# A change to a kernel

A Trainium2 kernel in raw Bass. Each change is traced through the code before it is run; then its result is given, and at the end why.

## The inputs

From the reference program:

~~~python
D_MODEL = 1024
BATCH = 1
SEQ = 256
DEPTH = 1
N_MIXERS = 2
EPS = 1e-6
ATT_Q_HEADS = 16
ATT_KV_HEADS = 4
ATT_GROUP = ATT_Q_HEADS // ATT_KV_HEADS
ATT_HEAD_DIM = 64
WINDOW = 128
ATT_BLOCK = 128
REL_BUCKETS = 32
REL_MAX_DIST = 128
RET_HEADS = 4
RET_QK_DIM = D_MODEL // RET_HEADS
RET_V_DIM = 2 * RET_QK_DIM
RET_CHUNK = 128
ROPE_BASE = 10000.0
FFN_HIDDEN = -(-8 * D_MODEL // (3 * 256)) * 256
DEPTH_2 = 2
GRID_W = 64
CTX_LEN = 256
LN_EPS = 1e-5
HEAD_DIM = 64
N_HEADS_A = D_MODEL // (2 * HEAD_DIM)
V_DIM = 2 * HEAD_DIM
QK_W = N_HEADS_A * 2 * HEAD_DIM
V_W = N_HEADS_A * V_DIM
ATTN_OUT = V_W
ATTN_SCALE = HEAD_DIM ** -0.5
Q_BLOCK = 128
ROPE_AXIS_PAIRS = HEAD_DIM // 4
CHUNK = 128
SGU_GROUPS = 4
SGU_W = D_MODEL // 2
SGU_GC = SGU_W // SGU_GROUPS
AB_IN = 2 * QK_W + V_W + 2 * SGU_W
AB_OUT = ATTN_OUT + SGU_W
AB_SPLITS = [QK_W, 2 * QK_W, 2 * QK_W + V_W, 2 * QK_W + V_W + SGU_W]
POOL_WINDOWS = (2, 4, 8, 16)
N_POOL_GROUPS = len(POOL_WINDOWS)
P_HEADS = 8
def setup_inputs(seed=0):
    out = dict(first_inputs(seed))
    for name, value in second_inputs(seed + 1).items():
        if name != "x":
            out[name + "_2"] = value
    return out
def setup_inputs(seed=0):
    import zlib
    import numpy as np
    out = dict(_drawn_inputs(seed))
    spreads = {}
    factors = {'att_sink': 64.0,
     'mix_norm_pre': 3.535,
     'mix_norm_post': 2.702,
     'ffn_norm_post': 3.246,
     'ada_b_2': 2.995,
     'diff_lam_2': 5.476,
     'diff_norm_g_2': 23.652,
     'sgu_ln_g_2': 22.225,
     'sgu_ln_b_2': 45.488,
     'sgu_b_2': 7.431,
     'pool_scale_2': 4.878}
    for name, (base, spread) in spreads.items():
        noise = np.random.default_rng([zlib.crc32(name.encode()), seed]).standard_normal(out[name].shape)
        drawn = base * np.exp(spread * noise) if base else spread * noise
        out[name] = __import__('jax').numpy.asarray(drawn.astype(out[name].dtype))
    for name, factor in factors.items():
        out[name] = (out[name] * factor).astype(out[name].dtype)
    return out
~~~

## The kernel

This version passes the check below. Parts that the changes do not touch are left out, as marked.

~~~python
from contextlib import ExitStack
import numpy as np
import concourse.bass as bass
from concourse import mybir
F32 = mybir.dt.float32
F32R = mybir.dt.float32r
U32 = mybir.dt.uint32
I32 = mybir.dt.int32
ALU = mybir.AluOpType
ACT = mybir.ActivationFunctionType
X = mybir.AxisListType.X
D = 1024
EPS = 1e-6
LN_EPS = 1e-5
ALPHA = 4.0 ** 0.25
HID = 2816
NEG = -1e30
QKV, WO, FI, FO, IN, AO, END = 0, 6, 10, 32, 43, 59, 65
QKV_ORDER = [0, 1, 4, 5, 2, 3]
WIN_ORDER = [0, 4, 8, 1, 5, 9, 2, 6, 10, 3, 7, 11, 14, 15, 12, 13]
AO_ORDER = [0, 1, 2, 4, 5, 3]
MOD_SLICE = [0, 1, 2, 3, 3, 4, 5, 6, 7, 8]
RING = list(range(2, 11)) + [13, 14, 15]
EARLY = {0: [7, 8, 9, 10], 1: [6, 13, 14, 15]}
class Once:
    def __init__(self, e):
        self.e, self.seen = e, {}
    def wait_ge(self, sem, value):
        if self.seen.get(id(sem), 0) < value:
            self.e.wait_ge(sem, value)
            self.seen[id(sem)] = value
def vada(m):
    return m + 1 + min(max(m - 23, 0), 8)
def quarters(n):
    return 8 if IN <= n < AO and 4 <= WIN_ORDER[n - IN] < 12 else 4
def make_plan():
    plan = []
    P = lambda *t: plan.append(t)
    turn = [0]
    def bank(rot):
        turn[0] += 1
        return rot[turn[0] % len(rot)]
    def ada(*ms):
        for m in ms:
            P("lda", m)
            P("ada", m)
    def gemm(n, *banks):
        for q in range(quarters(n)):
            P("gq", n, q, *banks)
    def split(n):
        P("split", n, 0)
        P("split", n, 1)
    def mod(s, b):
        P("modp", s, b)
        P("mod", s, b)
    def xt(i, c, b):
        P("xp", i, c, b)
        P("xt", i, c, b)
        if c:
            P("xl", i, c - 1)
        if c == 7:
            P("xl", i, c)
    def row(w, h, b):
        if h == 0:
            P("rowv", w)
        else:
            P("rowp", w, h - 1, b)
            P("rowa", w, h - 1, b)
    low, first = (0, 1, 2), (0, 1, 2, 4, 5, 6, 7, 3)
    P("init")
    P("rms", 0)
    P("normed", 0)
    for c in range(8):
        if c < 7:
            P("xp", 0, c, first[c])
    ada(*range(6))
    P("bias")
    P("be")
    ada(6)
    P("small2")
    ada(7)
    P("ldw", 0)
    P("split", 0, 0)
    P("split", 0, 1)
    mod(0, 3)
    P("xp", 0, 7, 3)
    P("ldw", 1)
    P("g", 1)
    for c in range(8):
        P("xt", 0, c, first[c])
        if c:
            P("xl", 0, c - 1)
    P("xl", 0, 7)
    split(1)
    for n in range(3):
        P("ldw", n + 2)
        ada(8 + 2 * n)
        gemm(n, n)
        P("evac", n)
        split(n + 2)
        ada(9 + 2 * n)
    P("ldw", 5)
    for q in range(2):
        P("gq", 3, q, 4)
    fill = {0: [(3, 2), (3, 3)], 1: [(4, 0), (4, 1)], 2: [(4, 2), (4, 3)], 3: [(5, 0), (5, 1)], 4: [(5, 2), (5, 3)]}
    fill |= {9 + 4 * i + q: [(WO + i, q)] for i in range(3) for q in range(4)}
    halves = {1: (5, 0), 2: (5, 1), 3: (6, 0), 4: (6, 1), 5: (7, 0), 6: (7, 1), 13: (8, 0), 14: (8, 1), 17: (9, 0),
              18: (9, 1), 20: (10, 0), 21: (10, 1)}
    adas = {0: 14, 1: 15} | {m - 9: m for m in range(16, 24)}
    for n in range(22):
        if 0 <= n - 5 < 16:
            P("ao", n - 5)
        if 0 <= n - 4 < 16:
            P("at", n - 4)
        if n == 5:
            P("modp", 1, 7)
        elif n == 17:
            P("modp", 2, 0)
        for k, q in fill.get(n, []):
            P("gq", k, q, *([k if k > 3 else 4] if k < WO else []))
            if k < WO and q == 3:
                P("evac", k)
        if 0 <= n - 2 < 16:
            P("an", n - 2)
        if n in adas:
            ada(adas[n])
        if n in halves:
            if halves[n][0] > 5 and halves[n][1] == 0:
                P("ldw", halves[n][0])
            P("split", *halves[n])
        if 0 <= n - 5 < 16:
            P("aol", n - 5)
        if n == 6:
            P("mod", 1, 7)
        elif n == 18:
            P("mod", 2, 0)
            P("gc")
        if n < 16:
            P("as", n)
        if n >= 19:
            row(0, n - 19, 1)
    P("ldw", FI + 1)
    gemm(WO + 3)
    P("post", 0, 0)
    P("post", 0, 1)
    P("pre")
    P("g", 2)
    for c in range(8):
        xt(1, c, bank(low))
    split(FI + 1)
    at = {2 * k: 24 + k for k in range(8)} | {18: 32, 20: 33}
    for i in range(22):
        n = FI + i
        P("ldw", n + 2)
        if i < 3:
            row(1, i, 3)
        if i in at:
            ada(at[i])
        if i == 16:
            mod(3, 3)
            mod(4, 3)
        gemm(n, bank(low))
        P("evac", n)
        split(n + 2)
    P("s12")
    at = {0: [34], 1: [35], 2: [36], 3: [37], 4: [38], 5: [39], 8: [40, 41], 9: [42]}
    for i in range(11):
        n = FO + i
        P("ldw", n + 2)
        ada(*at.get(i, []))
        if i == 7:
            mod(5, 3)
        gemm(n)
        if i < 10:
            split(n + 2)
    P("post", 1, 0)
    P("post", 1, 1)
    P("ring3")
    P("ldctx")
    P("ldlam")
    for c in range(8):
        xt(2, c, 4 + c % 4)
    split(IN + 1)
    def products():
        group, rope, pend = 0, 0, None
        for i in range(16):
            n, tile = IN + i, WIN_ORDER[i]
            for q in range(quarters(n)):
                b = 6 + group % 2
                P("gq", n, q, b)
                if q in (2, 5) and pend is not None:
                    P("rope2", *pend)
                    pend = None
                if q == 3:
                    P("evac", n, b, rope)
                    if tile < 8:
                        pend = (rope, tile)
                        rope += 1
                    group += 1
                elif q == 7:
                    P("evc", n, b)
                    group += 1
                if q == quarters(n) - 1:
                    P("ldw", n + 2)
                    split(n + 2)
                yield
    steps = iter(range(43, 72))
    mods = {47: 6, 55: 7, 63: 8}
    due = []
    def step(b):
        if len(due) > 1:
            mod(due[0], b)
            due.clear()
        elif due:
            due.append(None)
            return
        m = next(steps, None)
        if m is not None:
            ada(m)
            if m in mods:
                due.append(mods[m])
    def turn_head(h, b):
        P("xp", 4, h, b)
        P("xt", 4, h, b)
        P("xl", 4, h)
    def part(i):
        n = AO + i
        for q in range(4):
            P("gq", n, q)
            yield
            if q == 3 and i < 4:
                P("ldw", n + 2)
                split(n + 2)
    def fillers():
        yield from products()
        for i in range(5):
            yield from part(i)
    g = fillers()
    for k in range(20):
        if k < 8:
            xt(3, k, k % 4)
        if k == 8:
            P("lam")
            P("gn8")
        if k % 5 == 4:
            step(5)
        next(g)
    norms = {(14, 2): 0, (15, 0): 1, (15, 4): 2, (16, 0): 3}
    gates = {(16, 3): 0, (16, 4): 1, (17, 1): 2, (17, 3): 3}
    places = (1, 2, 3, 4, 5, 6, 7, 8, 9, 10, 11, 13)
    units = range(16)
    for n in range(18):
        for k in range(5):
            if k == 0:
                if n - 2 in units:
                    P("do", n - 2)
            elif k == 1:
                if n in units:
                    P("ds", n)
                if n - 2 in units:
                    P("dc", n - 2)
            elif k == 2:
                if n - 1 in units:
                    P("dt", n - 1)
                if n in units:
                    P("dm", n)
                if n > 4 and n % 4 == 1:
                    P("hs", n // 4 - 1)
            elif k == 3:
                if n - 1 in units:
                    P("da", n - 1)
                if n in units:
                    P("de", n)
                if n > 4 and n % 4 == 1:
                    P("hq", n // 4 - 1)
                if n > 5 and n % 4 in (2, 3):
                    turn_head(2 * ((n - 6) // 4) + n % 4 - 2, 4 if n < 14 else 3)
            else:
                if n in units:
                    P("dn", n)
                if n > 4 and n % 4 == 1:
                    P("hs2", n // 4 - 1)
            if (n, k) in norms:
                P("gn", norms[n, k])
            if k == 4 and n != 14 or k == 0 and n in places:
                step(5 if n < 15 else 2)
            if n in (6, 7, 8) and k == 4:
                row(2, n - 6, 5)
            if (n, k) in gates:
                P("gate", gates[n, k], k % 2)
            if (n, k) == (17, 0):
                P("rowv", 3)
            if n == 17 and k in (2, 4):
                row(3, k // 2, k // 2 - 1)
            next(g)
    turn_head(6, 2)
    next(g)
    turn_head(7, 3)
    P("rowv", 4)
    next(g)
    row(4, 1, 0)
    next(g)
    row(4, 2, 1)
    next(g)
    P("fold", 0)
    P("sc", 0)
    for _ in g:
        pass
    for _ in part(5):
        pass
    high = (4, 5, 6)
    def column(ly, s4, i):
        b = 4 + i % 2
        pq, last = ("pq", ly, s4, i, 0, 256), ("pqe", ly, s4, i, 0, 256, b)
        return pq + (0, 4, b), pq + (4, 8, b), last
    def narrow(ly, t, s4, i, b):
        lo, hi = 128 * t, 128 * t + 128
        return ("pq", ly, s4, i, lo, hi, 0, 8, b), ("pqe", ly, s4, i, lo, hi, b)
    def ramp(ly):
        pieces = [("rt", ly, 0, 0, piece) for piece in range(1, 6)]
        if ly == 0:
            P("modp", 9, 2)
        P("tt", ly, 0)
        if ly == 0:
            P("mod", 9, 2)
        for i in range(2):
            plan.extend(narrow(ly, 0, 0, i, 4 + i))
        P("rt", ly, 0, 0, 0)
        if ly == 0:
            P("rn", 0, 1)
            P("rnb", 0, 1)
        plan.extend(pieces[:2])
        for i in range(2, 4):
            plan.extend(narrow(ly, 0, 0, i, 2 + i))
        P("rt", ly, 0, 1, 0)
        if ly == 0:
            P("tt", 0, 1)
            plan.extend(pieces[2:])
            for i in range(2):
                plan.extend(narrow(0, 0, 1, i, 4 + i))
            for i in range(4):
                plan.extend(narrow(0, 1, 0, i, 4 + i % 3))
        else:
            for c in range(8):
                P("grp", 1, c, c % 2)
            P("po", 1)
            plan.extend(pieces[2:])
        P("h", ly, 0)
        P("rt", ly, 0, 1, 1)
        P("rt", ly, 0, 1, 2)
        P("ldq", ly, 6)
        P("ldq", ly, 7)
    def rowsteps(w, b):
        yield [("rowv", w)]
        for q in range(2):
            yield [("rowp", w, q, b)]
            yield [("rowa", w, q, b)]
    def between(ly):
        for t in range(2):
            yield [("x", 2 * (2 * ly) + t)]
        if ly == 0:
            yield [("cols",)]
            for w in (5, 6, 7, 8):
                yield from rowsteps(w, 3)
        else:
            yield from rowsteps(9, 3)
        yield [("ldr", 2 * ly + 1)]
    def behind_peer(t):
        yield [("brn", t)]
        yield from ([], [])
        for half in range(2):
            yield [("btp", t, half)]
            yield [("bte", t, half)]
        yield []
        yield [("x", 2 + t)]
    def pool_in(t, s2, b):
        for q in range(2):
            yield [("pi", t, s2, q, b)]
            yield []
        yield [("pie", t, s2, b)]
    def rest(ly):
        if ly == 0:
            yield [("ldp", 0), ("ldp", 1)]
            yield from behind_peer(0)
            yield from pool_in(0, 0, 4)
        else:
            yield [("frn", 0)]
            yield [("x", 6), ("out", 0)]
    def beside(ly):
        at = [[] for _ in range(256)]
        for head in range(1, 16):
            t, h = divmod(head, 8)
            start, apart = {1: (-2, 1), 2: (16, 2)}.get(head, (16 * head - 20, 3))
            if head > 1:
                at[start - (2 if head < 4 else 6)].append(("rt", ly, t, h, 0))
            for piece in range(3 if head == 1 else 1, 6):
                at[start + apart * (piece - 1)].append(("rt", ly, t, h, piece))
            if t == 0 and h > 2:
                for q in range(2):
                    one, two, copy = column(ly, h // 2, 2 * (h % 2) + q)
                    late = 3 if head == 3 else 0
                    at[start - (13 if q else 20) + late].append(one)
                    at[start - (10 if q else 16) + late].append(two)
                    at[start - (7 if q else 12) + late].append(copy)
        columns = {16: (1, 1, 0), 24: (1, 1, 1)}
        if ly:
            at[3].append(("rn", 1, 1))
            at[4].append(("rnb", 1, 1))
            at[7].append(("tt", 1, 1))
            columns = {4: (0, 1, 0), 8: (0, 1, 1)} | {14 + 8 * i: (1, i // 4, i % 4) for i in range(6)}
        for j, (t, s4, i) in columns.items():
            products, copy = narrow(ly, t, s4, i, 6)
            at[j].append(products)
            at[j + 2].append(copy)
        at[30].append(("h", ly, 1))
        gaps = [j for j in range(49, 128) if j % 16 in (1, 4, 7, 9, 11, 13)]
        for j, what in zip(gaps, between(ly)):
            at[j] += what
        for j, what in zip(range(232, 256), rest(ly)):
            at[j] += what
        return at
    def experts(ly):
        at = beside(ly)
        for m in range(256):
            n = 256 * ly + m
            P("ga", n)
            P("dot", n)
            P("tail", n)
            plan.extend(at[m])
    def go(steps):
        for what in steps:
            plan.extend(what)
# ... lines 433 to 470 left out
def tenants(plan):
    last, count, where = {}, {}, {}
    rings = {"w": [0, 1, 2, 11, 12], "q": [0, 1], "p": [7, 8, 2, 3, 9, 10]}
    turn = {k: 0 for k in rings}
    used, held, gathers = {k: -1 for k in RING}, {}, 0
    final = {(a[0], a[1]): place for place, (kind, *a) in enumerate(plan) if kind == "pq"}
    for place, (kind, *a) in enumerate(plan):
# ... lines 478 to 503 left out
        own = (k, kind == "ga")
        where[name] = (k, count.get(own, 0), last.get(k))
        count[own] = count.get(own, 0) + 1
        last[k] = name
    return where
class Count:
    def __init__(self):
        self.n = 0
    def up(self):
        self.n += 1
        return self.n
NAME = {"xp": 3, "xt": 3, "mod": 2, "modp": 2, "gq": 3, "evac": 2, "rowp": 3, "rowa": 3, "pi": 4, "pie": 3, "band": 3, "grp": 3,
        "btp": 3, "bte": 3, "pqe": 5, "gate": 2}
class Places:
    def __init__(self, plan):
        self.at, count = {}, {}
        self.bank, self.ev, self.rs, self.rn = {}, {}, {}, {}
        self.tt_p, self.tt_a, self.tt_v = {}, {}, {}
        self.last_pq, self.pq_of, self.pqe_for, self.rope_part = {}, {}, {}, {}
        self.evc, self.dual, self.use, self.turned_by = {}, {}, {}, {}
        ev = rs = rn = tp = ta = tv = pq = 0
        uses, lows, halves = 0, 0, [0, 0]
        for kind, *a in plan:
            name = (kind, *a)[:NAME.get(kind, 9)]
            group = (kind, a[3]) if kind == "rt" else kind
            count[group] = count.get(group, 0) + 1
            self.at[name] = count[group]
            if kind == "gq" and len(a) > 2:
                self.bank[a[0]] = a[2]
# ... lines 533 to 539 left out
            if kind == "evc":
                ev += 1
                self.evc[a[0]] = ev
                self.dual[a[0]] = count[kind]
            if kind in ("xt", "gate"):
                uses += 1
# ... lines 546 to 576 left out
            if kind == "pqe":
                ly, s4, i, lo, hi, b = a
                for t in range(lo // 128, hi // 128):
                    self.pqe_for[ly, t, 2 * s4 + i // 2] = count[kind]
        w = {t: IN + i for i, t in enumerate(WIN_ORDER)}
        self.ev_g, self.ev_u = self.ev[w[15]], [self.ev[w[12]], self.ev[w[13]]]
        self.keys, self.values = [self.evc[w[4 + p]] for p in range(4)], [self.evc[w[8 + p]] for p in range(4)]
    def __call__(self, *name):
        return self.at[name]
    @staticmethod
    def on_dve(kind, t, half):
        return half == 1 and t == (0 if kind == "tt" else 1)
def build(nc, I, out):
    ctx = ExitStack()
    with ctx:
        BASE = 16512
# ... lines 593 to 595 left out
        def at(name, kb, shape, dt=F32):
            return nc.alloc_sbuf_tensor_at(name, shape, dt, offset=BASE + int(kb * 1024))
        small_at = [52 * 1024]
        def sb(name, shape, dt=F32):
            n = 4 * int(np.prod(shape[1:]))
            o = small_at[0]
            small_at[0] += (n + 31) // 32 * 32
            assert small_at[0] <= 60 * 1024
            return nc.alloc_sbuf_tensor_at(name, shape, dt, offset=BASE + o)
        def sem(name):
            return ctx.enter_context(nc.semaphore(name))
        XS = at("XS", 0, [128, 2, D])
        H = at("H", 8, [128, 2, D])
        R = [at(f"R{i}", 16 + 4 * i, [128, D]) for i in range(6)]
        CP = at("CP", 40, [128, 912])
        ident, cosT, sinT = CP[:, 0:128], CP[:, 128:384], CP[:, 384:640]
        rotM, iota, flip = CP[:, 640:768], CP[:, 768:784], CP[:, 784:912]
        ACC = at("ACC", 44, [128, 2048])
        junk = at("junk", 60, [128, 1024])[:, :]
        XH, XL = at("XH", 64, [128, 8, 256], F32R), at("XL", 72, [128, 8, 256], F32R)
        WH = [at(f"WH{i}", 104 + 16 * i, [128, 2048], F32R) for i in range(2)]
        WL = [at(f"WL{i}", 112 + 16 * i, [128, 2048], F32R) for i in range(2)]
        XT = at("XT", 204, [128, 3, 256])
        QT, KT, VV = at("QT", 136, [128, 8, 256]), at("KT", 144, [128, 2, 256]), at("VV", 146, [128, 2, 256])
        BE = at("BE", 148, [128, 16, 384])
        Pb = [at(f"P{i}", kb, [128, 2, 256]) for i, kb in enumerate((172, 174, 176, 178, 202))]
        PTb = [at(f"PT{i}", 180 + 2 * i, [128, 4, 128]) for i in range(2)]
        ZB = at("ZB", 184, [128, 5, 16])
        AOH, AOL = at("AOH", 8, [128, 8, 256], F32R), at("AOL", 194, [128, 8, 256], F32R)
        tabk, relb, tabs = at("tabk", 186, [32, 1024]), at("relb", 190, [32, 16]), at("tabs", 191, [16, 512])
        GH, GL = at("GH", 136, [128, 22, 256], F32R), at("GL", 158, [128, 22, 256], F32R)
        SIL = [at(f"SIL{i}", 180 + 2 * i, [128, 512]) for i in range(3)]
        ACX = at("ACX", 190, [128, 2048])
        CH, CL = at("CH", 136, [128, 8, 256], F32R), at("CL", 144, [128, 8, 256], F32R)
        K2, V2, Q2 = at("K2", 152, [128, 8, 512]), at("V2", 168, [128, 4, D]), at("Q2", 184, [128, 8, 256])
        uT, gv = at("uT", 192, [128, 4, 256]), at("gv", 196, [128, 2, 512])
        RO = [at(f"RO{i}", 200 + 2 * i, [128, 512]) for i in range(2)]
        GSH, GSL = at("GSH", 136, [128, 4, 256], F32R), at("GSL", 140, [128, 4, 256], F32R)
        Eb = [at(f"E{i}", 24 + 2 * i, [128, 512]) for i in range(6)]
        aTb = [at(f"AT{i}", 36 + 2 * i, [128, 512]) for i in range(2)]
        OB = [at(f"OB{i}", 60 + 2 * i, [128, 4, 128]) for i in range(2)]
# ... lines 637 to 641 left out
        HT = at("HT", 64, [128, 8, 256])
        PQ, KK = at("PQ", 104, [128, 16, 256]), at("KK", 120, [128, 16, 128])
        SCR = at("SCR", 200, [128, 1280])
# ... lines 645 to 647 left out
        WS = [at(f"W{i}", 80 + 8 * i, [128, 2048]) for i in range(3)] + [
# ... lines 649 to 651 left out
        SM = at("SM", 200, [128, 3, 128])
# ... lines 653 to 655 left out
        CS = sb("CS", [128, 24])
        MC = [sb(f"MC{i}", [128, 48]) for i in range(3)]
        MX = sb("MX", [128, 16])
        G1c, G2c, G2c2 = sb("G1c", [128, 16]), sb("G2c", [128, 8]), sb("G2c2", [128, 16])
        GN, tiny = sb("GN", [128, 1]), sb("tiny", [128, 1])
        SZ = sb("SZ", [128, 16])
        bs, mv = sb("bs", [128, 2, 2, 6]), sb("mv", [128, 2, 2])
        st = sb("st", [128, 64])
        SK = sb("SK", [128, 16])
        TV, TI, TF = sb("TV", [128, 2, 16]), sb("TI", [128, 2, 16], U32), sb("TF", [128, 2, 16])
        BV, BI = sb("BV", [128, 16]), sb("BI", [128, 16], U32)
        BA, BAf, IA = sb("BA", [128, 32], U32), sb("BAf", [128, 32]), sb("IA", [128, 48])
        EI = [sb(f"EI{i}", [128, 128], I32) for i in range(2)]
        GT = [sb(f"GT{i}", [128, 128]) for i in range(2)]
        DOT, CF, CG = sb("DOT", [128, 128]), sb("CF", [128, 128]), sb("CG", [128, 128])
        mg = sb("mg", [128, 2])
        lam = st[:, 16:17]
        PS = ctx.enter_context(nc.psum_tensor("PS", [128, 8, 512], F32))
        tab_d = nc.dram_tensor("rel_tab", [16, 512], F32, kind="Internal")
# ... lines 675 to 680 left out
        def small_src(name):
            a = I[name]
            if name in ("ln_g_2", "ln_b_2"):
                a = a[0, 1:2, :]
            if len(a.shape) == 1:
                return a.rearrange("(a b) -> a b", b=128)
            return a.rearrange("r (a b) -> (r a) b", b=128)
        def spread(src):
            return src.partition_broadcast(128).rearrange("p a n -> p (a n)")
        def yb(t):
            return PS[:, 4 + 2 * t:6 + 2 * t, :].rearrange("p a b -> p (a b)")
        def fb(t):
            return PS[:, 2 * t:2 * t + 2, :].rearrange("p a b -> p (a b)")
        def two(b):
            return PS[:, b, :].rearrange("p (c n) -> p c n", c=2)
        def chunk(x, i, t):
            return x[:, i, t * 128:(t + 1) * 128]
        def heads(ap):
            return ap.rearrange("p (a b) -> p a b", a=8)
# ... lines 700 to 725 left out
        def scores(ly, t, h):
            return {(0, 0, 0): 3, (1, 0, 0): 3, (1, 0, 1): 2}.get((ly, t, h), 7)
        def slot(*name):
            k, n, _ = where[name]
            return WS[k], d_gath[k] if name[0] == "ga" else d_slot[k], 16 * (n + 1)
# ... lines 731 to 745 left out
        def last_in(k):
            return [name for name, place in where.items() if place[0] == k][-1]
        y_free = [vacated(last_in(11)), vacated(last_in(12))]
        ROWS = [(MC[0][:, 16:24], R[0], R[1][:, :], 0.0), (MC[0][:, 40:48], R[1], junk, 0.0),
# ... lines 750 to 753 left out
        XTS = [(H, XH, XL, G1c, MC[0]), (H, XH, XL, G2c, MC[0][:, 24:32]), (XS, XH, XL, G1c, MC[1]),
# ... lines 755 to 768 left out
        def in_kind(n):
            t = WIN_ORDER[n - IN]
            return "q" if t < 4 else "k" if t < 8 else "v" if t < 12 else "u" if t < 14 else "g"
        def slab(w, r0, c0):
            return w[r0:r0 + 512, c0:c0 + 512].rearrange("(k p) n -> p k n", p=128)
        def by_k(ap, k):
            return ap[:, :].rearrange("p (k n) -> p k n", k=k)
        def arena(ly):
            return (p_part, 65) if ly == 0 else (p_po, 1)
        def tt_done(name):
            return nth.tt_a[name], nth.tt_v[name]
        block = ctx.enter_context(nc.Block())
        @block.sync
        def _(e):
            w = Once(e)
            for kind, *a in plan:
                if kind == "init":
                    e.dma_start(CP[:, :], I["k_cp"]).then_inc(d_cp, 16)
                    w.wait_ge(g_init, 1)
                    o = 0
# ... lines 789 to 930 left out
        def _(e):
            w = Once(e)
            def act(o, i, f, **kw):
                return e.activation(o, i, f, **kw)
            def sqrt_of(z, n, scale=1.0):
                w.wait_ge(v_ms, n)
                act(z, z, ACT.Sqrt, scale=scale).then_inc(a_rt, 1)
            for kind, *a in plan:
# ... lines 939 to 984 left out
                elif kind == "split":
                    n, i = a
                    d, arrived, count = slot("ldw", n)
                    z = slice(1024 * i, 1024 * i + 1024)
                    w.wait_ge(arrived, count)
                    if n >= 2:
                        w.wait_ge(p_part, n - 1)
# ... lines 992 to 1206 left out
                elif kind == "tail":
# ... lines 1208 to 1215 left out
                    if n >= 4:
                        w.wait_ge(p_dg, n - 3)
                    act(dgb[n % 4][:, :], ident, ACT.Copy, scale=CG[:, j:j + 1]).then_inc(a_dg, 1)
                elif kind == "pie":
                    t, s2, b = a
# ... lines 1221 to 1233 left out
        def _(e):
            w = Once(e)
            own = Count()
            def rstd(z, n, eps, place):
                e.tensor_scalar(z, z, 1.0 / n, eps, ALU.mult, ALU.add).then_inc(v_ms, 1)
                w.wait_ge(a_rt, place)
                e.reciprocal(z, z).then_inc(v_rs, 1)
                w.wait_ge(v_rs, place)
            def res_sum(name, t, y, row):
                e.tensor_tensor(H[:, t, :], y, row[:, :], ALU.mult).then_inc(v_rb, 1)
                w.wait_ge(v_rb, nth.rn[name])
                if name == ("rn", 0, t):
                    w.wait_ge(p_xt, nth("xp", 2, 7))
                e.scalar_tensor_tensor(out=XS[:, t, :], in0=XS[:, t, :], scalar=ALPHA, in1=H[:, t, :],
                                       op0=ALU.mult, op1=ALU.add).then_inc(v_own, 1)
                w.wait_ge(v_own, own.up())
# ... lines 1250 to 1262 left out
            def affine(dst, src, grow, brow):
                e.tensor_tensor(dst, src, grow[:, :], ALU.mult).then_inc(v_own, 1)
                w.wait_ge(v_own, own.up())
                return e.tensor_tensor(dst, dst, brow[:, :], ALU.add)
            def low(dl, z, dh, u):
                w.wait_ge(a_xth, u + 1)
                e.tensor_tensor(dl, z, dh.bitcast(F32), ALU.subtract).then_inc(v_xtl, 1)
            for kind, *a in plan:
# ... lines 1271 to 1338 left out
                elif kind == "ada":
                    m = a[0]
                    d, arrived, count = slot("lda", m)
                    both = 24 <= m < 32
                    w.wait_ge(arrived, count)
                    w.wait_ge(a_cs, 1)
                    for x in range(2 if both else 1):
# ... lines 1346 to 1366 left out
                elif kind == "split":
                    n, i = a
                    d, arrived, count = slot("ldw", n)
                    z = slice(1024 * i, 1024 * i + 1024)
                    w.wait_ge(a_hi, 2 * n + i + 1)
# ... lines 1372 to 1514 left out
                elif kind == "dm":
# ... lines 1516 to 1518 left out
                    if n >= 3:
                        w.wait_ge(p_dt, n - 2)
                    e.tensor_reduce(z[:, 0:2], PS[:, 0:2, :], X, ALU.max, negate=True).then_inc(v_own, 1)
                    w.wait_ge(v_own, own.up())
                    e.tensor_scalar(z[:, 0:2], z[:, 0:2], 0.125, None, ALU.mult).then_inc(v_dm, 1)
# ... lines 1524 to 1558 left out
                elif kind == "sc":
                    ly = a[0]
                    M = MC[1 + ly]
# ... lines 1562 to 1637 left out
                elif kind == "cols":
                    M = MC[2]
# ... lines 1640 to 1705 left out
                        e.tensor_reduce(IA[:, 0:32], eq, X, ALU.add).then_inc(v_own, 1)
                        own.up()
                    elif piece == 5:
                        w.wait_ge(v_own, own.n)
                        e.scalar_tensor_tensor(out=IA[:, 32:48], in0=IA[:, 0:16], scalar=128.0, in1=IA[:, 16:32],
                                               op0=ALU.mult, op1=ALU.add).then_inc(v_own, 1)
                        w.wait_ge(v_own, own.up())
                        e.tensor_copy(EI[t][:, h * 16:(h + 1) * 16], IA[:, 32:48]).then_inc(v_ei, 1)
                        w.wait_ge(a_ex, nth("rt", ly, t, h, 3))
                        g = GT[t][:, h * 16:(h + 1) * 16]
                        e.reciprocal(mg[:, 1:2], mg[:, 0:1]).then_inc(v_own, 1)
                        w.wait_ge(v_own, own.up())
                        e.tensor_scalar(g, g, mg[:, 1:2], None, ALU.mult).then_inc(v_gt, 1)
                elif kind == "dot":
                    n = a[0]
                    ly, t, j = n // 256, n // 128 % 2, n % 128
                    d, arrived, count = slot("ga", n)
                    w.wait_ge(arrived, count)
                    w.wait_ge(v_h, 2 * ly + t + 1)
                    if n:
                        w.wait_ge(v_dot, n)
                    if n >= 128:
                        w.wait_ge(a_dg, n // 128 * 128)
                    e.tensor_tensor_reduce(junk, H[:, t, :], d[:, 0:D], 1.0, 0.0, ALU.mult, ALU.add,
                                           DOT[:, j:j + 1]).then_inc(v_dot, 1)
        @block.tensor
        def _(e):
            w = Once(e)
            free = {b: [] for b in range(8)}
            def take(b):
                for s, n in free[b]:
                    w.wait_ge(s, n)
            def mm3(o, lh, ll, rh, rl, first, last):
                e.matmul(o, lh, rh, start=first, stop=False)
                e.matmul(o, lh, rl, start=False, stop=False)
                return e.matmul(o, ll, rh, start=False, stop=last)
            def turned(i, k):
                w.wait_ge(a_xth, nth.use["xt", i, k])
                w.wait_ge(v_xtl, nth.use["xt", i, k])
            def split_half(n, i):
                w.wait_ge(a_hi, 2 * n + i + 1)
                w.wait_ge(v_lo, 2 * n + i + 1)
            def to_t(n, i, b, q):
                h, l = WH[n % 2], WL[n % 2]
                xh, xl = XTS[i][1:3]
                m = q // 2
                for k in range(4 * (q % 2), 4 * (q % 2) + 4):
                    turned(i, k)
                    split_half(n, k // 4)
                    z = slice(k * 256 + m * 128, k * 256 + m * 128 + 128)
                    p = mm3(PS[:, b, m * 256:(m + 1) * 256], h[:, z], l[:, z], xh[:, k, :], xl[:, k, :], k == 0, k == 7)
                return p
            def to_n(n, i, b, q):
                h, l = WH[n % 2], WL[n % 2]
                xh, xl = XTS[i][1:3]
                t = q // 2
                for k in range(4 * (q % 2), 4 * (q % 2) + 4):
                    turned(i, k)
                    split_half(n, k // 4)
                    z = slice(k * 256, k * 256 + 256)
                    p = mm3(PS[:, b, t * 256:(t + 1) * 256], chunk(xh, k, t), chunk(xl, k, t), h[:, z], l[:, z], k == 0,
                            k == 7)
                return p
            def out_part(n, i, r, nk, x, q):
                h, l = WH[n % 2], WL[n % 2]
                k, t = q // 2, q % 2
                if 2 * i + 2 == nk:
                    k, t = t, k
                xh, xl = x(2 * r + k, t)
                first, last = 2 * i + k == 0, 2 * i + k == nk - 1
                split_half(n, k)
                for j in range(2):
                    b = 4 + 2 * t + j
                    z = slice(k * 1024 + j * 512, k * 1024 + j * 512 + 512)
                    if first:
                        take(b)
                    p = mm3(PS[:, b, :], xh, xl, h[:, z], l[:, z], first, last)
                if 2 * i + 2 == nk and q == 1:
                    p.then_inc(p_y, 1)
                return p
            def both(xh, xl):
                return lambda i, t: (chunk(xh, i, t), chunk(xl, i, t))
            def xin(i, t):
                if i < 8:
                    turned(4, i)
                    return chunk(XTS[4][1], i, t), chunk(XTS[4][2], i, t)
                w.wait_ge(a_xth, nth.use["gate", i - 8])
                w.wait_ge(v_xtl, nth.use["gate", i - 8])
                return chunk(GSH, i - 8, t), chunk(GSL, i - 8, t)
            for kind, *a in plan:
                if kind == "init":
                    w.wait_ge(d_sm, 128)
                    w.wait_ge(d_cp, 16)
                    e.transpose(PS[:, 0, 0:128], SM[:, 0, :], ident).then_inc(p_small, 1)
                    free[0] = [(v_small, 1)]
                elif kind == "small2":
                    w.wait_ge(d_sm2, 144)
                    for z in (1, 2):
                        take(3)
                        e.transpose(PS[:, 3, 0:128], SM[:, z, :], ident).then_inc(p_small, 1)
                        free[3] = [(v_small, z + 1)]
                elif kind == "bias":
                    w.wait_ge(d_tab, 32)
                    take(3)
                    e.matmul(PS[0:16, 3, :], relb[:, :], tabk[:, 0:512], start=True, stop=True).then_inc(p_bias, 1)
                    free[3] = [(v_bias, 1)]
                elif kind == "modp":
                    s, b = a
                    src = ACX if s == 4 else ACC
                    w.wait_ge(g_init, 2)
                    w.wait_ge(v_ada, vada(8 * MOD_SLICE[s] + 7))
                    take(b)
                    for j in range(16):
                        p = e.matmul(PS[:, b, j:j + 1], src[:, j * 128:(j + 1) * 128], ones[:, 0:1],
                                     start=True, stop=True)
                    p.then_inc(p_mod, 1)
                    free[b] = [(v_mod, s + 1)]
                elif kind == "xp":
                    i, c, b = a
                    src = XTS[i][0]
                    if i < 2:
                        n = i and (3 if c > 3 else 2)
                        w.wait_ge(a_nm, n or 1)
                        w.wait_ge(v_nm, n or 1)
                    elif i == 2 and c < 4:
                        w.wait_ge(v_adh, 4)
                    elif i == 2:
                        w.wait_ge(v_add, 4)
                    elif i == 3:
                        w.wait_ge(d_ctx, 16)
                    else:
                        w.wait_ge(v_hs, c // 2 + 1)
                    take(b)
                    for t in range(2):
                        x = OB[c // 2 % 2][:, 2 * (c % 2) + t, :] if i == 4 else src[:, t, c * 128:(c + 1) * 128]
                        p = e.transpose(PS[:, b, t * 128:(t + 1) * 128], x, ident)
                    p.then_inc(p_xt, 1)
                    free[b] = [(a_xtm if c % 2 else v_xtm, nth.turned_by["xt", i, c])]
                elif kind == "gq":
                    n, q = a[:2]
                    if n < WO:
                        b = a[2]
                        if q == 0:
                            take(b)
                        p = to_t(n, 0, b, q) if QKV_ORDER[n] < 5 else to_n(n, 0, b, q)
                        free[b] = [(a_ev, nth.ev[n])]
                    elif n < FI:
                        c = 4 * (n - WO) + 4
                        w.wait_ge(a_ao, c)
                        w.wait_ge(v_ao, c)
                        p = out_part(n, n - WO, n - WO, 8, both(AOH, AOL), q)
                    elif n < FO:
                        b = a[2]
                        if q == 0:
                            take(b)
                        p = to_t(n, 1, b, q)
                        half = (n - FI) % 2
                        free[b] = [(v_ff, (n - FI) // 2 + 1)] if half else [(a_ev, nth.ev[n])]
                    elif n < IN:
                        w.wait_ge(a_ff, 11)
                        w.wait_ge(v_ffl, 11)
                        p = out_part(n, n - FO, n - FO, 22, both(GH, GL), q)
                    elif n < AO:
                        b = a[2]
                        if q % 4 == 0:
                            take(b)
                        work = to_t if in_kind(n) in "qku" else to_n
                        p = work(n, 3 if q > 3 else 2, b, q % 4)
                        if q == 3 and quarters(n) == 8:
                            p.then_inc(p_x, 1)
                        free[b] = [(a_ev, nth.evc[n] if q > 3 else nth.ev[n])]
                    else:
                        p = out_part(n, n - AO, AO_ORDER[n - AO], 12, xin, q)
                    if q == quarters(n) - 1:
                        p.then_inc(p_part, 1)
                elif kind == "post":
                    r, t = a
                    free[4 + 2 * t], free[5 + 2 * t] = [(v_nb, 4 * r + 2 * t + 2)], [(a_sq, 3 + 7 * r + 2 * t)]
                elif kind == "as":
                    n = a[0]
                    s2, i, t = units[n]
                    w.wait_ge(a_ev, nth.ev[5 if s2 else 2])
                    for j in range(2):
                        hp = slice(64 * j, 64 * j + 64)
                        take(j)
                        p = e.matmul(PS[:, j, 0:256], QT[hp, 4 * s2 + i, t * 128:(t + 1) * 128],
                                     KT[hp, s2, :], start=True, stop=True)
                    p.then_inc(p_as, 1)
                    free[0], free[1] = [(v_as, 2 * n + 1)], [(v_as, 2 * n + 2)]
                elif kind == "at":
                    n = a[0]
                    P, b = Pb[n % 5], 2
                    w.wait_ge(g_an, n + 1)
                    take(b)
                    for q in range(4):
                        j, kb = q // 2, q % 2
                        p = e.transpose(PS[:, b, q * 128:(q + 1) * 128], P[:, j, kb * 128:(kb + 1) * 128], ident)
                    p.then_inc(p_at, 1)
                    free[b] = [(a_at, n + 1)]
                elif kind == "ao":
                    n = a[0]
                    s2, i, t = units[n]
                    PT = PTb[n % 2]
                    w.wait_ge(a_at, n + 1)
                    w.wait_ge(a_ev, nth.ev[3])
                    take(3)
                    for j in range(2):
                        g = 2 * s2 + j
# ... lines 1914 to 1918 left out
                elif kind == "rowp":
                    r, q, b = a
                    via = ROWS[r][2]
                    w.wait_ge(a_rv, r + 1)
                    take(b)
                    for c in range(4):
                        p = e.matmul(PS[:, b, c * 128:(c + 1) * 128], via[:, (4 * q + c) * 128:(4 * q + c + 1) * 128],
                                     ident, start=True, stop=True)
                    p.then_inc(p_row, 1)
                    free[b] = [(a_row, 2 * r + q + 1)]
                elif kind == "rope2":
                    i, b = a[0], 4
                    w.wait_ge(a_ev, nth.ev[nth.rope_part[i]])
                    take(b)
                    e.matmul(PS[:, b, :], rotM, RO[i % 2][:, :], start=True, stop=True).then_inc(p_rope, 1)
                    free[b] = [(v_rp, i + 1)]
                elif kind == "ds":
# ... lines 1936 to 1939 left out
                    for m in range(2):
                        hp, b = slice(64 * m, 64 * m + 64), m
                        take(b)
                        p = e.matmul(PS[:, b, :], Q2[hp, hd, t * 128:(t + 1) * 128], K2[hp, hd, :], start=True, stop=True)
                        free[b] = [(a_ds, 2 * n + m + 1)]
                    p.then_inc(p_ds, 1)
                elif kind == "dt":
                    n = a[0]
                    E = Eb[2 * (n % 3)]
                    w.wait_ge(v_dn, n + 1)
                    take(2)
                    for kb in range(4):
                        p = e.transpose(PS[:, 2, kb * 128:(kb + 1) * 128], E[:, kb * 128:(kb + 1) * 128], ident)
                    p.then_inc(p_dt, 1)
                    free[2] = [(a_dt, n + 1)]
                elif kind == "do":
# ... lines 1956 to 1958 left out
                    w.wait_ge(a_ev, nth.values[hd // 2])
                    take(3)
                    for kb in range(4):
                        p = e.matmul(PS[:, 3, 0:128], aTb[n % 2][:, kb * 128:(kb + 1) * 128],
# ... lines 1963 to 1965 left out
                elif kind == "gate":
                    g, b = a
                    w.wait_ge(v_gvn, 2)
                    w.wait_ge(d_gn, 64)
                    take(b)
                    for t in range(2):
                        p = e.matmul(PS[:, b, t * 128:(t + 1) * 128], gv[:, t, g * 128:(g + 1) * 128], wsT[:, g, :],
                                     start=True, stop=True)
                    p.then_inc(p_gate, 1)
                    free[b] = [(v_gb, g + 1)]
# ... lines 1976 to 1981 left out
                elif kind in ("tt", "btp"):
                    t = a[1] if kind == "tt" else a[0]
                    w.wait_ge(v_rn, nth.rn["rn", *a] if kind == "tt" else nth.rn["brn", t])
                    for half in range(2) if kind == "tt" else (a[1],):
                        b = 2 * t + half
                        take(b)
                        for c in range(4 * half, 4 * half + 4):
                            p = e.transpose(PS[:, b, (c % 4) * 128:(c % 4) * 128 + 128], XS[:, t, c * 128:(c + 1) * 128],
                                            ident)
                        p.then_inc(p_tt, 1)
                        name = ("tt", *a) if kind == "tt" else ("bte", t, half)
# ... lines 1993 to 1997 left out
                elif kind == "pq":
# ... lines 1999 to 2004 left out
                    if k0 == 0:
                        take(b)
                    for k in range(k0, k1):
                        d, arrived, count = slot("ldq", ly, 2 * s4 + k // 4)
                        w.wait_ge(arrived, count)
                        p = e.matmul(PS[:, b, lo:hi], by_k(d, 4)[:, k % 4, i * 128:(i + 1) * 128], HT[:, k, lo:hi],
                                     start=(k == 0), stop=(k == 7))
# ... lines 2012 to 2014 left out
                elif kind == "rt" and a[3] == 0:
# ... lines 2016 to 2018 left out
                    b = scores(ly, t, h)
                    take(b)
                    for q in range(2):
                        c = 2 * h + q
                        p = e.matmul(PS[:, b, q * 128:(q + 1) * 128], chunk(PQ, c, t), KK[:, c, :], start=True, stop=True)
                    p.then_inc(p_rt, 1)
                    free[b] = [(v_r7, nth("rt", ly, t, h, 2))]
                elif kind == "tail":
# ... lines 2027 to 2030 left out
                    for q in range(2):
                        if j == 0:
                            take(2 * t + q)
                        p = e.matmul(PS[:, 2 * t + q, :], dgb[n % 4][:, :], d[:, D + q * 512:D + (q + 1) * 512],
                                     start=(j == 0), stop=(j == 127))
                    p.then_inc(p_dg, 1)
                elif kind == "pi":
# ... lines 2038 to 2040 left out
                    if nv:
                        w.wait_ge(v_tt, nv)
                    d, arrived, count = slot("ldp", 2 * s2 + q)
                    w.wait_ge(arrived, count)
                    if q == 0:
                        take(b)
                    for k in range(4):
                        i = 4 * q + k
# ... lines 2049 to 2052 left out
                elif kind == "band":
                    t, c, b = a
                    d, arrived, count = slot("ldp", 4)
                    bd = d[:, :].rearrange("p (g t n) -> p g t n", g=4, t=2)
                    w.wait_ge(a_pi, 4)
                    w.wait_ge(arrived, count)
                    take(b)
                    for s in range(2):
                        p = e.matmul(PS[:, b, 0:128], Z[:, s, c * 128:(c + 1) * 128],
# ... lines 2062 to 2064 left out
                elif kind == "grp":
                    t, c, b = a
                    g = c // 2
                    d, arrived, count = slot("ldp", 5)
                    wg = d[:, :].rearrange("p (g k n) -> p g k n", g=4, k=2)
                    w.wait_ge(a_band, nth("band", t, 2 * g + 1))
                    w.wait_ge(arrived, count)
                    take(b)
                    for k in range(2):
                        p = e.matmul(PS[:, b, 0:128], wg[:, g, k, (c % 2) * 128:(c % 2) * 128 + 128],
# ... lines 2075 to 2077 left out
                elif kind == "po":
                    t = a[0]
                    for i in range(8):
                        d, arrived, count = slot("ldp", 6 + i // 2)
                        w.wait_ge(arrived, count)
                        w.wait_ge(a_grp, nth("grp", t, i))
                        for j in range(2):
                            b = 4 + 2 * t + j
                            if i == 0:
                                take(b)
                            p = e.matmul(PS[:, b, :], chunk(m2, i, t), by_k(d, 2)[:, i % 2, j * 512:(j + 1) * 512],
                                         start=(i == 0), stop=(i == 7))
# ... lines 2090 to 2127 left out
def tiled(w):
    n = w.shape[1] // 256
    return np.ascontiguousarray(w.reshape(8, 128, n, 256).transpose(2, 1, 0, 3).reshape(n, 128, 2048))
_INS = ["x", "c", "rel_bias", "att_sink", "ada_w", "ada_b", "mix_norm_pre", "mix_norm_post",
# ... lines 2132 to 2134 left out
def kernel(**inputs):
# ... lines 2136 to 2157 left out
    aps = {n: nc.dram_tensor("in_" + n, a.shape, _mybir.dt.from_np(a.dtype), kind="ExternalInput").ap()
           for n, a in arrays.items()}
    out = nc.dram_tensor("out_0", (1, 256, 1024), _mybir.dt.float32, kind="ExternalOutput").ap()
# ... lines 2161 to 2164 left out
~~~

## The check

Each version is built for the chip and then run in the instruction-level simulator with its race detector on. The run must end, and the outputs must be finite and agree with the reference within bounds. A version can fail by a data race, a semaphore race, a deadlock, NaN or inf, wrong values, a read of memory that it has not written, or a refusal by the build. The simulator fills memory that was never written with NaN and refuses most reads of bytes that still belong to an earlier tile.

## Change 1, to the kernel above

~~~diff
--- before.py
+++ after.py
@@ -77,7 +77,9 @@
     P("bias")
     P("be")
     ada(6)
+    P("keep", 3, 8)
     P("small2")
+    P("keep", 3, 2)
     ada(7)
     P("ldw", 0)
     P("split", 0, 0)
@@ -143,6 +145,7 @@
     gemm(WO + 3)
     P("post", 0, 0)
     P("post", 0, 1)
+    P("keep", 3, 7)
     P("pre")
     P("g", 2)
     for c in range(8):
@@ -175,6 +178,7 @@
             split(n + 2)
     P("post", 1, 0)
     P("post", 1, 1)
+    P("keep", 3, 4)
     P("ring3")
     P("ldctx")
     P("ldlam")
@@ -319,8 +323,11 @@
     def ramp(ly):
         pieces = [("rt", ly, 0, 0, piece) for piece in range(1, 6)]
         if ly == 0:
+            P("keep", 2, 1)
             P("modp", 9, 2)
+        P("keep", 1, 2 - ly)
         P("tt", ly, 0)
+        P("keep", 5, 1)
         if ly == 0:
             P("mod", 9, 2)
         for i in range(2):
@@ -1798,6 +1805,11 @@
                     w.wait_ge(d_cp, 16)
                     e.transpose(PS[:, 0, 0:128], SM[:, 0, :], ident).then_inc(p_small, 1)
                     free[0] = [(v_small, 1)]
+                elif kind == "keep":
+                    b, count = a
+                    take(b)
+                    for i in range(count):
+                        e.matmul(PS[:, b, :], ident, CP[:, 0:512], start=True, stop=True)
                 elif kind == "small2":
                     w.wait_ge(d_sm2, 144)
                     for z in (1, 2):
~~~

### Trace

1. Hunks in order.
   - Plan start: `P("keep", 3, 8)` before `small2`, `P("keep", 3, 2)` after it. Bank 3.
   - After `post 0`: `P("keep", 3, 7)`. Bank 3.
   - After `post 1`: `P("keep", 3, 4)`. Bank 3.
   - `ramp(ly)`: `keep 2 1` before `modp 9 2` (ly 0 only), `keep 1 (2 - ly)` before `tt`, `keep 5 1` after `tt`. Banks 2, 1, 5.
   - Tensor block: a `keep` branch does `take(b)`, then `count` matmuls of `ident` by `CP[:, 0:512]` into `PS[:, b, :]`. It has no increment and leaves `free[b]` unchanged.

2. Operand legality. The output is [128, 512] fp32 = 2048 bytes, exactly one bank. The stationary operand is [128, 128] and the moving one [128, 512], both F32 in SBUF. `bias` already streams 512 fp32 columns. Both operands start at partition 0, and K = 128 agrees.

3. Are the CP bytes written first? `e.dma_start(CP[:, :], I["k_cp"]).then_inc(d_cp, 16)` fills all 912 columns, and the tensor queue runs `w.wait_ge(d_cp, 16)` in `init`, ahead of every `keep`. Columns 0:512 are `ident`, `cosT` and half of `sinT`. CP spans 40 to 43.6 KiB; `R5` and `AT1` end at 40 and `ACC` begins at 44, so no printed buffer overlaps it. Some allocations are left out, so a late tenant of the cosine columns cannot be excluded from the print.

4. First trip, bank 3. `bias` leaves `free[3] = [(v_bias, 1)]`. The seven early `xp` use banks 0, 1, 2, 4, 5, 6, 7, so bank 3 has no other tenant. `keep 3 8` waits for v_bias >= 1 and writes eight times. `small2` with z = 1 takes the same wait, then transposes. Could a `keep` write land after that transpose? The Trainium skill's TensorE page says MATMULs start and complete in program order, so the transpose lands last and p_small covers everything before it.

5. Second `keep`, count 2. `small2` ends with `free[3] = [(v_small, 3)]`. `keep` waits for 3, so the Vector copy of z = 2 is done before the overwrite. Is that a cycle? `small2` precedes `keep` in the plan for every engine, and its transposes are already issued; nothing printed makes that copy depend on later TensorE work. `modp 0 3` then finds the same list.

6. After `post 0`, count 7. Bank 3 last served `ao 15`. The assignment to `free[3]` there is left out, but each `ao n` opens with `take(3)` over the bank that `ao n-1` filled. Moreover `gq` on WO+3 had c = 16 and waited for `a_ao` and `v_ao` at 16. No accumulation is open in bank 3: `out_part` uses 4 to 7. The next user is `rowp 1 0 3`, which starts fresh.

7. After `post 1`, count 4. Bank 3 last held `modp 5`, with `free[3] = [(v_mod, 6)]`; the matching `mod 5` follows it directly in the plan, long before. The next tenant, `xt(3, 3, 3)`, opens with take(3).

8. Ramp, bank 2, ly 0. `keep` is directly followed by `modp 9 2`, whose own `take(2)` has the identical list. Prior users such as `turn_head(6, 2)` put their reader in it. The 16 one-column matmuls then overwrite columns 0 to 15 in order, and only written columns matter to a reader after p_mod.

9. Ramp, bank 1. `keep` sits before the `v_rn` wait of `tt`, so does that wait protect bank 1? The `rn` that `tt(ly, 0)` waits for in both ramps follows an output in `yb(0)` = banks 4 and 5. For ly 0, `rowp 4 1 1` left `(a_row, ...)` in `free[1]`. For ly 1, the expert sums in banks 0 and 1 are followed by `btp 0`, which waits for `brn` and itself overwrites bank 1; the later release lines of bank 1 are left out, yet `tt` relies on the same list for bank 1.

10. Ramp, bank 5, the place most open to doubt. `out_part` and `po` write bank 5 without setting `free[5]` in the printed lines, so `take(5)` might be stale. But `tt(ly, 0)` stands just before on the same queue and runs `w.wait_ge(v_rn, nth.rn["rn", *a] ...)`; that result is formed from y, after `res_sum` has read it, and its own product wait precedes the sum. So banks 4 and 5 are consumed. `keep` writes 5, then `pq` with i = 1 takes 5 and starts anew. The evacuation of `tt` reads banks 0 and 1, not 5.

11. Bookkeeping. `Places` counts `keep` under its own kind, so no other count moves. `count` in the branch is reassigned by each `slot(...)` before use. `tenants` is partly left out; kinds such as `bias` that own no slot pass it already. No semaphore is incremented, so no wait shifts.

12. Weighing. The new matmuls are discarded filler, each behind a bank release or a wait already on the queue. The riskiest access is the bank 5 write, closed by the `v_rn` wait in `tt`; the residue is unseen aliasing of CP. The forecast is that the version passes.

Verdict before the run: it passes the check (chance of passing: 90 in 100).

### Result

The version passed the check. It also gave the right result on a Trainium2 chip.

## Why change 1 passed

A near version failed with a data race:

~~~text
PsumBankConflict: PSUM bank conflict (core 0): DVE READ(PS) and the earlier PE WRITE(PS) both use PSUM bank 6, partitions 0-31, and nothing orders them: the earlier instruction is PE instruction #3653 and engine DVE is only synchronized with PE instructions through #3652.
Prior Instruction I-16592 :  PE Matmult out=[dt.float32@PS_set+3072:[[4096, 128], [1, 512]]] in=[dt.float32@CP_57_set:[[912, 128], [1, 512]], dt.float32@CP_57_set:[[912, 128], [1, 128]]] start_tensor_calc=True stop_tensor_calc=True tile_size=(128, 128) tile_position=(0, 0) 
[cut]
~~~

From that version to this one:

~~~diff
--- before.py
+++ after.py
@@ -328,5 +328,5 @@
         P("keep", 1, 2 - ly)
         P("tt", ly, 0)
-        P("keep", 6, 1)
+        P("keep", 5, 1)
         if ly == 0:
             P("mod", 9, 2)
~~~

The riskiest write is `P("keep", 5, 1)`. The printed `post` branch sets `free[5]` only for the outputs of `post 0` and `post 1`; nothing printed adds a reader of the output that `rn` takes ahead of a ramp, so the print does not show that `take(5)` guards that y. A line that keeps it right is in `tt`, just before it on the tensor queue: `w.wait_ge(v_rn, nth.rn["rn", *a] if kind == "tt" else nth.rn["brn", t])`. With a = (ly, 0) it waits for the residual sum of t = 0. That sum waits for the product in `res_sum` that reads y; that y is `yb(0)`, banks 4 and 5, is inferred, since the `rn` branch is left out. The next `pq` with i = 1 starts bank 5 afresh.

The near version wrote bank 6, half of `yb(1)`, banks 6 and 7. Its reader for ly 0 is `P("rn", 0, 1)`, which stands later in the plan than `keep`, so no wait on t = 0 covers it. The message shows a PE write at `PS_set+3072`, and 3072 / 512 = bank 6, with CP operands of 512 and 128 columns, which is the `keep` matmul. The DVE read is ordered only through PE instruction #3652, while the write is #3653. The read is likely the product in `res_sum`, since the message does not name it. The code fixes which y is still live; the message supplies the conflict. The Trainium skill's PSUM page asks for a guard by bank and quadrant. The overwrite would also destroy y; those values are not shown by the run.

The trace in hindsight. Step 10 decided it: it did not rest on `take(5)` but on the `v_rn` wait, which protects y. It did not note that the same wait leaves banks 6 and 7 uncovered, and the near version's message shows the conflict for bank 6.

Step 3 left open a later tenant of the CP columns, and step 9 rested on a left-out release line for bank 1. Step 6 noted that the `free[3]` assignment of `ao` is left out, but closed through the waits at 16. Step 11 rested on partly left-out `tenants`. The simulator run reports no race or bad read from any of these on its schedule, and the chip run gave the right result.

To carry over. When filler matmuls are added into a PSUM bank, find the last live data of that bank and check that a wait already passed on the tensor queue covers its reader for that same tile t; the bank's release list may not include that reader.
